# A change to a kernel

A Trainium2 kernel in Tile. Each change is traced through the code before it is run; then its result is given, and at the end why.

## The inputs

From the reference program:

~~~python
D_MODEL = 1024
BATCH = 1
SEQ = 512
DEPTH = 2
DEC_BATCH = 1
DEC_SEQ = 1024
PAST_LEN = 128
N_MIXERS = 2
N_A_LAYERS = (DEPTH + 1) // 2
N_B_LAYERS = DEPTH // 2
A_HEADS = 8
A_Q_LORA = 384
A_KV_LORA = 256
A_NOPE = 128
A_ROPE = 64
A_V = 128
A_WIDTH = A_HEADS * A_V
A_IN = A_Q_LORA + A_KV_LORA + A_ROPE + A_WIDTH
ROPE_THETA = 10000.0
Q_BLOCK = 128
B_WIDTH = 2 * D_MODEL
B_GROUPS = 8
B_GROUP_DIM = B_WIDTH // B_GROUPS
B_CHUNK = 128
B_IN = 3 * B_WIDTH
RMS_EPS = 1e-6
LN_EPS = 1e-5
kernel_name = "hybrid_mla_gmlp_encoder"
_first_inputs = setup_inputs
_narrow_inputs = setup_inputs
~~~

The reference program's inputs, by name, type and shape:

~~~text
x_prompt: float32 [1, 512, 1024]
x_sample: float32 [1, 1024, 1024]
norm_g: float32 [2, 1024]
final_g: float32 [1024]
a_w_in: float32 [1, 1024, 1728]
a_q_norm: float32 [1, 384]
a_kv_norm: float32 [1, 256]
a_w_q_up: float32 [1, 384, 1536]
a_w_kv_up: float32 [1, 256, 2048]
a_w_out: float32 [1, 1024, 1024]
b_w_in: float32 [1, 1024, 6144]
b_ln_g: float32 [1, 2048]
b_ln_b: float32 [1, 2048]
b_w_s: float32 [1, 8, 128, 128]
b_b_s: float32 [1, 8, 128]
b_w_out: float32 [1, 2048, 1024]
~~~

## The kernel

This version passes the check below. Parts that the changes do not touch are left out, as marked.

~~~python
from contextlib import ExitStack
import numpy as np
import concourse.bass as bass
import concourse.tile as tile
from concourse import mybir
from concourse.masks import make_identity
F32 = mybir.dt.float32
F32R = mybir.dt.float32r
AF = mybir.ActivationFunctionType
ALU = mybir.AluOpType
AX = mybir.AxisListType
D = 1024
KD = D // 128
# ... lines 14 to 18 left out
C = 512
V_NG0, V_NG1, V_FG, V_QG, V_KVG, V_LG, V_LB = 0, 8, 16, 24, 27, 29, 45
N_VEC = 61
H = 384
LEFT = ("A11", "A12", "S2", "S1", "S3", "S4", "A22")
BANK = "XYXZXZX"
PV = 28
class Weights:
# ... lines 27 to 32 left out
    def _load(self, i):
# ... lines 34 to 38 left out
        t = self.pool.tile([128, 1024], F32, tag="w_raw", bufs=3, name="w_raw")
# ... lines 40 to 42 left out
    def _split(self, i):
        made = self.made.pop(i, None)
        raw, n = made(*self.raw.pop(i, ())) if made else self.raw.pop(i)
        hi = self.pool.tile([128, 1024], F32R, tag="w_hi", bufs=3, name="w_hi")
        lo = self.pool.tile([128, 1024], F32R, tag="w_lo", bufs=3, name="w_lo")
        self.nc.scalar.copy(hi[:, :n], raw[:, :n])
# ... lines 49 to 69 left out
def trunk_kernel(tc, A):
# ... lines 71 to 74 left out
    def open_pool(name, side="left", **kw):
        es_p = ExitStack()
        p = es_p.enter_context(tc.tile_pool(
            name=name, bufs=1, side=side, reuse_waits="tile", **kw))
        opened[name] = es_p
        return p
    def close_pool(name):
        opened.pop(name).close()
    srcs = {}
    for i in range(14):
        srcs["wa", i] = A["wa"][i]
# ... lines 86 to 90 left out
    for G in range(2):
# ... lines 92 to 100 left out
    def step(fn, *keys):
        prog.append((keys, fn))
    st = {}
    def mm_tile(name="mm"):
        return st["ps"].tile([128, C], F32, tag=st["mm"], bufs=4, name=name)
    def big_tile(name="big"):
        return st["ps"].tile([128, 2 * C], F32, tag="big", bufs=2, name=name)
    def tmp(name="tmp", dtype=F32):
        return st["tp"].tile([128, C], dtype, tag="tmp", bufs=5, name=name)
# ... lines 110 to 115 left out
    def split(hi, lo, src):
        act.copy(hi, src)
# ... lines 118 to 122 left out
    def token_pow(ms, n_feat, eps, n=4):
        dve.tensor_scalar(out=ms[:, :n], in0=ms[:, :n], scalar1=1.0 / n_feat, scalar2=eps,
                          op0=ALU.mult, op1=ALU.add)
        r = st["tp"].tile([128, 4], F32, tag="rstd", bufs=4, name="rstd")
        pool_e.tensor_tensor(out=r[:, :n], in0=ms[:, :n], in1=st["mhalf"][:, :n], op=ALU.pow)
        return r
    def ms_tile():
        return st["tp"].tile([128, 4], F32, tag="ms", bufs=2, name="ms")
    def split_tmp(src):
        t = tmp("sh", F32R), tmp("sl", F32R)
# ... lines 133 to 135 left out
        ps = mm_tile("ps_n")
# ... lines 137 to 139 left out
    def norm_r(parts, n_feat, eps=RMS_EPS):
        ps = ones_mm(parts)
        dg = tmp("dg")
# ... lines 143 to 146 left out
    def norm_d(r):
        dg = tmp("dg")
# ... lines 149 to 152 left out
        ps = mm_tile("ps_st")
# ... lines 154 to 159 left out
        ps = mm_tile("ps_bc")
# ... lines 161 to 164 left out
    def sq_acc(acc, src, first, on_dve=False):
        if first:
            s = acc
        elif st["acc_n"] == 4:
            s = st["ap"].tile([128, C], F32, tag="sq", bufs=2, name="sq")
        else:
            s = tmp("sq")
# ... lines 172 to 177 left out
    def vec(i):
        return st["vec"][:, i:i + 1]
    def new_acc():
        return st["ap"].tile([128, C], F32, tag="acc", bufs=st["acc_n"], name="acc")
    def setup():
        st["W"] = Weights(nc, open_pool("w", side="right"), srcs, order, 1, 3)
        st["ps"], st["mm"] = open_pool("psum", space=bass.MemoryType.PSUM), "mm"
        const = open_pool("const")
        st["tp"] = open_pool("tmp")
        st["dram"] = open_pool("dram", space=bass.MemoryType.DRAM)
        st["ident"] = const.tile([128, 128], F32, name="ident")
        make_identity(nc, st["ident"])
        ones = tmp("ones")
        dve.memset(ones[:, :128], 1.0)
        st["onesr"] = const.tile([128, 128], F32R, name="onesr")
        act.copy(st["onesr"], ones[:, :128])
# ... lines 194 to 198 left out
        st["vec"] = const.tile([128, N_VEC], F32, name="vec")
        nc.sync.dma_start(out=st["vec"], in_=A["vec"])
        st["const"] = const
        act.copy(st["mhalf"], st["mhalf"])
        for g in range(3):
            for k in range(KD):
                st["x1d", g, k] = st["dram"].tile([128, C], F32, name=f"x1_{g}_{k}")
# ... lines 206 to 208 left out
    def ksl(k):
        return slice(k * 128, (k + 1) * 128)
    class AIn:
        def __init__(self, b, n_ch):
            self.b, self.n_ch = b, n_ch
        def open_in(self, side):
            st["ip", self.b] = st["ap"] = open_pool("in" + self.b, side=side)
# ... lines 216 to 218 left out
        def load_split(self, k, c, sq_on_dve=False):
            b, ip = self.b, st["ip", self.b]
            acc = st["acc", b, c]
            x = tmp("x")
            nc.sync.dma_start(out=x, in_=xsrc(b, k, c))
            hi = ip.tile([128, C], F32R, name=f"h_hi{k}_{c}")
            lo = ip.tile([128, C], F32R, name=f"h_lo{k}_{c}")
            act.activation(out=hi, in_=x, func=AF.Copy, scale=vec(V_NG0 + k))
            dve.scalar_tensor_tensor(
                out=lo, in0=x, scalar=vec(V_NG0 + k), in1=hi.bitcast(F32),
# ... lines 229 to 231 left out
        def stats0(self, c):
            st["n0", self.b, c] = split_tmp(st.pop(("acc", self.b, c)))
        def stats1(self, c):
            if self.b == "s":
                st["r0", self.b, c] = rstd_of(st.pop(("acc", self.b, c)), D)
            else:
                r = norm_r(st.pop(("n0", self.b, c)), D)
                st["n1", self.b, c] = norm_d(r)
        def stats2(self, c):
            if self.b == "s":
                bc = bcast_rstd(st.pop(("r0", self.b, c)))
            else:
                bc = ones_mm(st.pop(("n1", self.b, c)))
            t = st["ip", self.b].tile([128, C], F32, name=f"rbc{c}")
            act.copy(t, bc)
            st["rbc", self.b, c] = t
        def mm(self, f, c):
            wh, wl = st["W"].get(("wa", f))
            ps = mm_tile()
            mm3(ps, [(wh[:, ksl(k)], wl[:, ksl(k)], *st["h", self.b, k, c]) for k in range(KD)])
            st["aps", self.b, f, c] = ps
        def evac(self, f, c):
            b, n_ch = self.b, self.n_ch
            ps = st.pop(("aps", b, f, c))
            rbc = st["rbc", b, c]
            cc = slice(c * C, (c + 1) * C)
            if f < 5:
                if c == 0:
                    st["raw", b, f] = st["gp", b].tile(
                        [128, n_ch * C], F32, tag="g", bufs=8, name="raw")
                raw = st["raw", b, f][:, cc]
                dve.tensor_tensor(out=raw, in0=ps, in1=rbc, op=ALU.mult)
# ... lines 264 to 267 left out
            elif f == 5:
                kr = tmp("kr")
                dve.tensor_tensor(out=kr, in0=ps, in1=rbc, op=ALU.mult)
                cos, sin = tmp("cos"), tmp("sin")
                nc.sync.dma_start(out=cos, in_=A["cos"][:, cc])
                nc.sync.dma_start(out=sin, in_=A["sin"][:, cc])
                u = tmp("rope")
# ... lines 275 to 284 left out
            else:
                if c == 0:
                    st["gate", b, f - 6] = st["gp", b].tile(
                        [128, n_ch * C], F32, tag="g", bufs=8, name="gate")
                t = tmp("gt")
                dve.tensor_tensor(out=t, in0=ps, in1=rbc, op=ALU.mult)
                act.activation(out=st["gate", b, f - 6][:, cc], in_=t, func=AF.Silu)
        def lat0(self, kv, c):
            st["l0", self.b, kv, c] = split_tmp(st.pop(("lacc", self.b, bool(kv), c)))
        def lat1(self, kv, c):
            n = 256 if kv else 384
            if self.b == "s":
                st["l1", self.b, kv, c] = rstd_of(st.pop(("lacc", self.b, bool(kv), c)), n)
            else:
                st["l1", self.b, kv, c] = norm_d(norm_r(st.pop(("l0", self.b, kv, c)), n))
        def lat2(self, kv, c):
            b = self.b
            bc = (bcast_rstd if b == "s" else ones_mm)(st.pop(("l1", b, kv, c)))
            cc = slice(c * C, (c + 1) * C)
            for f in (3, 4) if kv else (0, 1, 2):
                raw = st["raw", b, f][:, cc]
                dve.scalar_tensor_tensor(out=raw, in0=raw, scalar=vec(V_QG + f), in1=bc,
# ... lines 307 to 312 left out
    def a_in_s():
        a = AIn("s", 2)
        def begin():
            st["gp", "s"] = open_pool("gates", side="right")
            st["lp", "s"] = open_pool("lats", side="right")
            st["krp", "s"] = open_pool("krs")
            a.open_in("left")
            W = st["W"]
            st["w0"] = [[W.pool.tile([128, 1024], F32R, tag="w_" + x, bufs=3, name="w0" + x)
                         for x in ("hi", "lo")] for _ in range(3)]
# ... lines 323 to 333 left out
        def k_step(k, c):
            def fn():
                if c == 0:
                    raw = st["W"].pool.tile([128, 384], F32, tag="w_raw", bufs=3, name="w0raw")
                    nc.sync.dma_start(out=raw, in_=A["wa0"][k])
                a.load_split(k, c, sq_on_dve=(c == 0))
                if c == 0:
                    for f in range(3):
                        split(st["w0"][f][0][:, ksl(k)], st["w0"][f][1][:, ksl(k)], raw[:, ksl(f)])
                if c == 1 and k == 0:
                    t = [big_tile(), big_tile()]
                    for f in range(3):
                        st["aps", "s", f, 1] = t[f // 2][:, (f % 2) * C:(f % 2 + 1) * C]
                if c == 0 or k < 4:
                    for f in range(3):
                        mm_part(f, c, [k])
                elif k == 7:
                    for f in range(3):
                        mm_part(f, c, range(4, 8))
            return fn
        for k in range(KD):
            step(k_step(k, 0))
        for k in range(KD):
# ... lines 357 to 375 left out
        for f in range(3, 14):
            for c in range(2):
                step(lambda f=f, c=c: a.mm(f, c), ("wa", f))
# ... lines 379 to 382 left out
        step(lambda: close_pool("ins"))
    def a_in_p(first):
        a = AIn("p", 1)
        def begin():
            close_pool("lats")
            a.open_in("right")
        prep = [begin] + [lambda k=k: a.load_split(k, 0) for k in range(KD)]
        prep.append(lambda: a.stats0(0))
        def begin2():
            close_pool("krs")
            st["gp", "p"] = open_pool("gatep")
            st["lp", "p"] = st["krp", "p"] = open_pool("latp")
# ... lines 395 to 403 left out
        steps = []
        for f in range(14):
            if f == 12:
                steps += first
            steps.append((lambda f=f: a.mm(f, 0), ("wa", f)))
            steps += [(e,) for e in extra.get(f, [])]
            if f >= 2:
                steps.append((lambda f=f: a.evac(f, 0),))
        return prep, steps
    def attention(b, n_ch):
# ... lines 414 to 416 left out
        def begin():
            ap = st["at", b] = open_pool("att" + b)
# ... lines 419 to 421 left out
        def p_k(h, c):
            def fn():
                wh, wl = st["W"].get(("wh", h))
                ps = mm_tile()
                cc = slice(c * C, (c + 1) * C)
                mm3(ps, [(wh[:, ksl(3 + k)], wl[:, ksl(3 + k)],
                          st["lat", b, 3 + k][0][:, cc], st["lat", b, 3 + k][1][:, cc])
                         for k in range(2)])
                if c == 0:
                    st["k", h] = [st["at", b].tile([128, T], F32R, tag="k" + x, bufs=2, name="k" + x)
                                  for x in "hl"]
                split(st["k", h][0][:, cc], st["k", h][1][:, cc], ps)
            return fn, ("wh", h)
        def p_q(h, c):
            def fn():
                wh, wl = st["W"].get(("wh", h))
                ps = mm_tile()
                cc = slice(c * C, (c + 1) * C)
                mm3(ps, [(wh[:, ksl(k)], wl[:, ksl(k)],
                          st["lat", b, k][0][:, cc], st["lat", b, k][1][:, cc])
                         for k in range(3)])
                st["q", h, c] = [st["at", b].tile([128, C], F32R, tag="q" + x, bufs=2, name="q" + x)
                                 for x in "hl"]
                split(st["q", h, c][0], st["q", h, c][1], ps)
            return fn, ("wh", h)
        def p_qr(p, c):
            cc = slice(c * C, (c + 1) * C)
            def f1():
# ... lines 450 to 454 left out
                qx, qs = st["qx"], st["qs"] = tmp("qx"), tmp("qs")
                act.copy(qx, ps)
# ... lines 457 to 463 left out
            def f3():
                qr = st["qx"]
                dve.tensor_tensor(out=qr, in0=qr, in1=st["qs"], op=ALU.add)
                for e in range(2):
                    t = st["at", b].tile([128, C], F32R, tag="qr", bufs=2 + n_ch, name="qr")
                    s, o = 64 * e, 64 * (1 - e)
                    act.copy(t[s:s + 64], qr[s:s + 64])
# ... lines 471 to 474 left out
        def p_v(p, i):
            def fn():
                wh, wl = st["W"].get(("wp", p))
                ps = mm_tile()
                for e in range(2):
                    tt = ksl(2 * i + e)
                    mm3(ps[:, e * 256:(e + 1) * 256],
                        [(st["lat", b, 3 + k][0][:, tt], st["lat", b, 3 + k][1][:, tt],
                          wh[:, 384 + k * 256:640 + k * 256], wl[:, 384 + k * 256:640 + k * 256])
                         for k in range(2)])
                t = [st["at", b].tile([128, 2, 256], F32R, tag=f"v{x}{i}", bufs=1, name="v" + x)
                     for x in "hl"]
                split(t[0].rearrange("p a b -> p (a b)"), t[1].rearrange("p a b -> p (a b)"), ps)
                st["v", p, i] = t
            return fn, ("wp", p)
        def scores(i):
# ... lines 491 to 493 left out
            for j2 in range(2):
# ... lines 495 to 497 left out
                cc = slice(kc * C, (kc + 1) * C)
# ... lines 499 to 506 left out
        def softmax1(i):
            s = st["s", i]
            sm = st["at", b].tile([128, 4, ns], F32, tag="sm", bufs=4, name="sm")
# ... lines 510 to 513 left out
            pt = st["at", b].tile([128, ns, T], F32, tag="p", bufs=2, name="p")
# ... lines 515 to 524 left out
        def transp(i):
            pt = st.pop(("p", i))[0].rearrange("p a b -> p (a b)")
            out = []
            for hf in range(2):
                ps = mm_tile("pst")
                for j in range(4):
                    pe.transpose(ps[:, ksl(j)], pt[:, ksl(hf * 4 + j)], st["ident"])
                out.append(ps)
            st["pst", i] = out
        def transp_evac(i):
            for j2, ps in enumerate(st.pop(("pst", i))):
                hf, e = (j2, i % 2) if n_ch == 2 else (0, j2)
                if e == 0:
                    st["pt", hf] = [st["at", b].tile([128, 4, 256], F32R, tag=f"pt{x}{hf}", bufs=1,
                                                     name="pt" + x) for x in "hl"]
                hi, lo = (t[:, :, ksl(e)] for t in st["pt", hf])
                split(hi, lo, ps.rearrange("p (a b) -> p a b", a=4))
        def pv(ci):
# ... lines 543 to 545 left out
            mm3(ps, [(st["v", h // 2, kt // 2][0][:, kt % 2, oh],
                      st["v", h // 2, kt // 2][1][:, kt % 2, oh],
                      st["pt", kt // 4][0][:, kt % 4, :], st["pt", kt // 4][1][:, kt % 4, :])
                     for kt in range(4 * n_ch)])
# ... lines 550 to 588 left out
        def main(weave, filler):
# ... lines 590 to 592 left out
            for i in range(n + 2):
                pc = pieces.get(i, [])
                if i >= n and filler:
                    step(*filler.pop(0))
# ... lines 597 to 625 left out
            step(lambda: close_pool("att" + b))
        return first, main
    class AOut:
        def __init__(self, b, n_ch, g0):
            self.b, self.n_ch, self.g0 = b, n_ch, g0
        def split_go(self, h, c):
            t = [st["go_pool"].tile([128, C], F32R, name=f"go{x}{h}") for x in "hl"]
            cc = slice(c * C, (c + 1) * C)
            split(t[0], t[1], st["gate", self.b, h][:, cc])
            st["go", self.b, h, c] = t
        def out(self, f, c):
            g = self.g0 + c
            x = tmp("x")
# ... lines 639 to 641 left out
            mm3(ps, [(wh[:, ksl(k)], wl[:, ksl(k)], *st["go", self.b, k, c]) for k in range(KD)])
# ... lines 643 to 647 left out
        def stats0(self, c):
            g = self.g0 + c
            st["n1", g] = split_tmp(st.pop(("acc1", g)))
        def stats(self, c):
            g = self.g0 + c
            r = norm_r(st.pop(("n1", g)), D)
            pool_e.tensor_copy(st["r1"][:, 4 * g:4 * g + 4], r)
    def b_setup():
        bp = st["b2"] = open_pool("b2", side="right")
# ... lines 657 to 660 left out
        st["h2a"] = open_pool("h2a", side="right")
        st["hq"] = open_pool("hq", side="right")
    def b_dram():
        dp = st["dram"]
        for vu in range(2):
            st["Sv", vu] = dp.tile([128, 4, 4, C], F32, name=f"sv{vu}")
        for i in range(16):
            st["Su", i] = dp.tile([128, 4, C], F32, name=f"su{i}")
        for k in range(KD):
            st["yd", k] = dp.tile([128, C], F32, name=f"yd{k}")
        for G in range(2):
            st["v2d", G] = dp.tile([128, 6, 2048], F32, name=f"v2d{G}")
            for d in range(16):
                st["sd", G, d] = dp.tile([128, 2 * H], F32, name=f"sd{G}_{d}")
    def b_bias(i):
        def fn():
            rs = mm_tile("rs")
            ones = tmp("ones")[:, :128]
            dve.memset(ones, 1.0)
            pe.matmul(rs, ones, st["wsT"][:, i * 4:(i + 1) * 4, :].rearrange("p a b -> p (a b)"),
                      start=True, stop=True)
            bs = tmp("bs")
            nc.sync.dma_start(out=bs, in_=A["bs"][:, i * C:(i + 1) * C].to_broadcast([128, C]))
            for j in range(8):
                d = 8 * i + j
                o = ksl(j // 2)
                dve.scalar_tensor_tensor(out=st["R"][:, d, :], in0=rs[:, o], scalar=vec(V_LB + d),
                                         in1=bs[:, o], op0=ALU.mult, op1=ALU.add)
        return fn
    def sums(o, x11, x12, x21, x22):
        for r, a, b, op in ((1, x21, x22, ALU.add), (0, o[1], x11, ALU.subtract),
# ... lines 692 to 707 stand in the diff
        vu, j = divmod(2 * n, PV)
        i, kt = divmod(j, 4)
        s, blk = AT[LEFT[i]]
        t = st["Sv", vu] if s else A["wv"][vu]
        return t[:, blk, kt:kt + 2, :].rearrange("p a b -> p (a b)")
    def bv_parts(G, q):
        hi, lo = st["W"].get(("bv", G, q // 2))
        o = slice(q % 2 * C, q % 2 * C + C)
        return hi[:, o], lo[:, o]
    def bu_src(G, n, j):
# ... lines 718 to 724 left out
        def m1(t, _):
            x = st["a", n, 1] = t
            o = [st["ws"].tile([128, 1024], F32, tag="su", bufs=4, name="su") for _ in range(2)]
            p = [t[:, h * C:(h + 1) * C] for t in o for h in range(2)]
            y = st.pop(("a", n, 0))
# ... lines 730 to 736 left out
        if j == 2:
            return None, lambda: (st.pop(("su", n)), 1024)
        return None, lambda: (st.pop(("a", n, 1))[:, C:], C)
# ... lines 740 to 742 left out
    def bu_parts(G, n, i):
        o = slice(PLACE[i][1] * C, PLACE[i][1] * C + C)
        return [t[:, o] for t in st["W"].get(bu_key(G, n, i))]
    def b_prep(G):
        Q = {}
        def load():
            for k in range(4):
                Q[k] = st["hq"].tile([128, 4, H], F32, name=f"hQ{k}")
                for j in range(2):
                    t0, t1 = 2 * H * G, 2 * H * (G + 1)
                    while t0 < t1:
                        g, o = divmod(t0, C)
                        h, q = divmod(t0 - 2 * H * G, H)
                        n = min(C - o, H - q, t1 - t0)
                        nc.sync.dma_start(out=Q[k][:, j + 2 * h, q:q + n],
                                          in_=st["x1d", g, k + 4 * j][:, o:o + n])
                        t0 += n
        def rb0(h):
            def fn():
                dg = tmp("dg")[:, :H]
                r = st["r1"][:, 6 * G + 3 * h:6 * G + 3 * h + 3]
                dve.tensor_tensor(out=dg.rearrange("p (a b) -> p a b", a=3),
                                  in0=st["ident"].unsqueeze(1).to_broadcast([128, 3, 128]),
                                  in1=r.unsqueeze(2).to_broadcast([128, 3, 128]), op=ALU.mult)
                t = tmp("sh", F32R), tmp("sl", F32R)
                split(t[0][:, :H], t[1][:, :H], dg)
                st["n2", h] = t
            return fn
        def rb1(h):
            def fn():
                a, b = st.pop(("n2", h))
                ps = mm_tile("ps_n")
# ... lines 775 to 782 stand in the diff
            hl = [t[:, j * H:(j + n) * H].rearrange("p (a b) -> p a b", a=n) for t in st[dst, k]]
            split(hl[0], hl[1], src)
        def first(k):
            def fn():
                q = Q[k]
# ... lines 788 to 794 stand in the diff
                split_to(k, "ga", 0, q[:, 0:2, :])
            return fn
        def second(k):
            def fn():
                q = Q[k]
                dve.tensor_tensor(out=q[:, 2, :], in0=q[:, 3, :], in1=q[:, 2, :], op=ALU.subtract)
                dve.tensor_tensor(out=q[:, 0, :], in0=q[:, 2, :], in1=q[:, 0, :], op=ALU.add)
                split_to(k, "ga", 2, q[:, 0:1, :])
            return fn
        def third(k):
            def fn():
                q = Q[k]
                x = tmp("t1")[:, :H].unsqueeze(1)
                dve.tensor_tensor(out=x, in0=q[:, 3:4, :], in1=q[:, 0:1, :], op=ALU.subtract)
                split_to(k, "ga", 3, x)
            return fn
        def fourth(k):
            def fn():
                q = Q[k]
                st["gb", k] = [st["h2b"].tile([128, 3 * H], F32R, tag=f"gb{e}{k}", bufs=1, name="gb" + e)
                               for e in "hl"]
                split_to(k, "gb", 0, q[:, 2:4, :])
            return fn
        def fifth(k):
            def fn():
                q = Q[k]
                dve.tensor_tensor(out=q[:, 1, :], in0=q[:, 1, :], in1=q[:, 0, :], op=ALU.subtract)
                split_to(k, "gb", 2, q[:, 1:2, :])
            return fn
        return [load] + [rb0(0), rb0(1), rb1(0), rb1(1)], [
            [f(k) for k in range(4)] for f in (first, second, third, fourth, fifth)]
    def right(i, k, o=slice(0, H)):
        t, j = (st["ga", k], i) if i < 4 else (st["gb", k], i - 4)
        return [a[:, j * H + o.start:j * H + o.stop] for a in t]
    def bank(role):
        return st["ps"].tile([128, C], F32, tag="x" if role == "X" else "y", bufs=4, name=role)
    def chain3(ps, lhs, rhs, first, last):
        (lh, ll), (rh, rl) = lhs, rhs
        pe.matmul(ps, lh, rh, start=first, stop=False, skip_group_check=True)
        pe.matmul(ps, lh, rl, start=False, stop=False, skip_group_check=True)
        pe.matmul(ps, ll, rh, start=False, stop=last, skip_group_check=True)
    def gather(i, ps, keep, new, n, sink):
        X, Y, Z = (ps.get(r) for r in "XYZ")
        def held(src):
            t = new("t")[:, :n]
            act.copy(t, src[:, :n])
# ... lines 841 to 843 left out
        elif i == 1:
            sink(0, 0, keep.pop("t1"), Y[:, :n])
# ... lines 846 to 849 left out
        elif i == 4:
            sink(1, 1, keep.pop("t5"), X[:, :n])
        elif i == 5:
            sink(0, 1, keep.pop("t2"), Z[:, :n])
        else:
            sink(1, 0, None, X[:, :n])
    def b_v(G):
        out = []
        for vu in range(2):
            banks = [{} for _ in range(3)]
            keeps = [{} for _ in range(3)]
            def sink_of(j, vu=vu):
                def sink(fi, th, held, ps):
                    tt, fc = 3 * th + j, 2 * vu + fi
                    if ("bn", tt) not in st:
                        st["bn", tt] = st["pv"].tile([128, 4, 6], F32, tag=f"bn{tt}", bufs=1, name="bn")
                    c = st["pv"].tile([128, C], F32, tag="c", bufs=5, name="c")
# ... lines 867 to 869 left out
                    act.activation(out=c, in_=ps, func=AF.Gelu)
                    dve.bn_stats(out=st["bn", tt][:, fc, :], in_=c)
                    nc.sync.dma_start(out=st["v2d", G][:, tt, fc * C:(fc + 1) * C], in_=c)
                return sink
            def new(_):
                return st["pv"].tile([128, C], F32, tag="t", bufs=4, name="t")
            for i in range(7):
                for k in range(4):
                    q = vu * PV + 4 * i + k
                    def fn(i=i, k=k, q=q, banks=banks, keeps=keeps, sink_of=sink_of, new=new):
                        w = bv_parts(G, q)
                        for j in range(3):
                            if k == 0 and i in (0, 1, 3):
                                banks[j][BANK[i]] = bank(BANK[i])
                            chain3(banks[j][BANK[i]], right(i, k, ksl(j)), w,
                                   k == 0 and i in (0, 1, 3), k == 3)
                        if k == 3:
                            for j in range(3):
                                gather(i, banks[j], keeps[j], new, C, sink_of(j))
                    out.append((fn, ("bv", G, q // 2)))
        def norm():
            mv = st["mv"]
            for tt in range(6):
                dve.bn_aggr(out=mv[:, tt, 0:2], in_=st.pop(("bn", tt)).rearrange("p a b -> p (a b)"))
            dve.tensor_scalar(out=mv[:, :6, 2], in0=mv[:, :6, 1], scalar1=LN_EPS, scalar2=None, op0=ALU.add)
            pool_e.tensor_tensor(out=mv[:, :6, 3], in0=mv[:, :6, 2], in1=st["mhalf"], op=ALU.pow)
        out.append((norm,))
# ... lines 897 to 909 stand in the diff
        def unit(n, func, outs, woven=()):
            banks, keep = {}, {}
            def sink(fi, th, held, ps):
                o = outs[fi]
                part = o[:, th * H:(th + 1) * H]
                if held is not None:
                    dve.tensor_tensor(out=part, in0=ps, in1=held, op=ALU.add)
                    if (fi, th) == (0, 1):
                        act.activation(out=o, in_=o, func=func)
                    elif fi:
                        act.activation(out=part, in_=part, func=func)
                else:
                    act.activation(out=part, in_=ps, func=func)
            for i in range(7):
                def fn(i=i):
                    wh, wl = bu_parts(G, n, i)
                    if i == 0:
                        for _ in range(2):
                            outs.append(st["pu"].tile([128, 2 * H], F32, tag="uo", bufs=6, name="uo"))
                    if i in (0, 1, 3):
                        banks[BANK[i]] = bank(BANK[i])
                    for k in range(4):
                        chain3(banks[BANK[i]][:, :H], (wh[:, ksl(k)], wl[:, ksl(k)]), right(i, k),
                               k == 0 and i in (0, 1, 3), k == 3)
# ... lines 934 to 940 stand in the diff
            def fn():
                d = 2 * p + e
                sv = st.pop("sv0", None) or new_sv()
                for h in range(2):
                    ps = bank("sv")
                    for j in range(3):
                        pe.matmul(ps[:, ksl(j)], st["vin", p][:, 3 * h + j, ksl(e)], st["wsT"][:, p, :],
                                  start=True, stop=True)
                    dve.scalar_tensor_tensor(
                        out=sv[:, h * H:(h + 1) * H].rearrange("p (a b) -> p a b", a=3),
                        in0=ps[:, :H].rearrange("p (a b) -> p a b", a=3),
                        scalar=vec(V_LG + d),
                        in1=st["R"][:, d:d + 1, :].to_broadcast([128, 3, 128]),
                        op0=ALU.mult, op1=ALU.add)
                dve.tensor_tensor(out=u[e], in0=sv, in1=u[e], op=ALU.mult)
            return fn
        def end(p, u, g):
            def fn():
                for e in range(2):
# ... lines 960 to 975 stand in the diff
            x = tmp("s")
            t0 = g * C
            while t0 < (g + 1) * C:
                G, o = divmod(t0, 2 * H)
                n = min(2 * H - o, (g + 1) * C - t0)
                nc.sync.dma_start(out=x[:, t0 - g * C:t0 - g * C + n], in_=st["sd", G, d][:, o:o + n])
                t0 += n
            hl = [st["pre"].tile([128, C], F32R, name=f"s{e}{d}") if d < pre else
                  st["po"].tile([128, C], F32R, tag="s" + e, bufs=24 if g else 15, name="s" + e)
                  for e in "hl"]
            split(hl[0], hl[1], x)
            st["sf", g, d] = hl
        return fn
    def b_out(g, extra, last):
        HC = C // 2
        ys = {}
        def fin0():
            st["f0"] = split_tmp(st.pop(("acc2", g)))
        def fin1():
            st["fr"] = norm_d(norm_r(st.pop("f0"), D))
        def fin2():
            bc = ones_mm(st.pop("fr"))
            if g == 0:
                st["bc0"] = st["hq"].tile([128, C], F32, name="bc0")
                act.copy(st["bc0"], bc)
# ... lines 1001 to 1008 stand in the diff
        def scale_out(bc, o):
            for f in range(KD):
                y = ys[f // 4][:, f % 4, o]
                dve.scalar_tensor_tensor(out=y, in0=y, scalar=vec(V_FG + f), in1=bc,
                                         op0=ALU.mult, op1=ALU.mult)
                nc.sync.dma_start(out=A["y"][f][:, g * C + o.start:g * C + o.stop], in_=y)
        def half_norm(hf, sq):
            ps = mm_tile("ps_st")
            for j in range(2):
                js = ksl(2 * hf + j)
# ... lines 1019 to 1024 left out
        def half_scale(hf):
            r = st.pop("hr")
            ps = mm_tile("ps_bc")
            for j in range(2):
                pe.matmul(ps[:, ksl(j)], r[:, j:j + 1].to_broadcast([128, 128]),
                          st["ident"], start=True, stop=True)
            scale_out(ps[:, :HC], slice(hf * HC, hf * HC + HC))
        def out(f, u, key, o):
            n = o.stop - o.start
            wh, wl = st["W"].get(key)
            if u == 0:
                st["ops", f] = mm_tile()
                st["xr", f] = tmp("xr")
                nc.sync.dma_start(out=st["xr", f][:, :n], in_=st["x1d", g, f][:, o])
            ps = st["ops", f][:, :n]
            for kk in range(KD):
                k = 8 * u + kk
                sh, sl = (t[:, o] for t in st["sf", g, k])
                pe.matmul(ps, wh[:, ksl(kk)], sh, start=(k == 0), stop=False)
                pe.matmul(ps, wh[:, ksl(kk)], sl, start=False, stop=False)
                pe.matmul(ps, wl[:, ksl(kk)], sh, start=False, stop=(k == 15))
            if u == 1:
                if g == 0:
                    y = tmp("y")
                elif f // 4 not in ys:
                    ys[f // 4] = st["po"].tile([128, 4, C], F32, tag="y", bufs=4, name="y")
# ... lines 1051 to 1055 left out
                if n == C:
                    sq_acc(st["acc2", g], y, f == 0)
                    if g == 0:
                        nc.sync.dma_start(out=st["yd", f], in_=y)
                    return
                sq = tmp("sq")[:, :n]
                act.activation(out=sq, in_=y, func=AF.Square)
                hf = o.start // HC
                if (f, hf) in ((6, 0), (7, 1)):
                    a = st["acc2", g][:, o]
                    pool_e.tensor_tensor(out=a, in0=a, in1=sq, op=ALU.add)
                else:
                    st["hsq"] = sq
        todo = [(f, "wbo", slice(0, C)) for f in range(KD)]
        if last:
# ... lines 1071 to 1077 stand in the diff
                if i == 8:
                    step((lambda: half_norm(0, st["hsq"])) if u == 0 else lambda: half_scale(0))
                for e in extra[:1]:
                    step(e)
                extra = extra[1:]
# ... lines 1083 to 1089 stand in the diff
    a_in_s()
    first_s, main_s = attention("s", 2)
    first_p, main_p = attention("p", 1)
    steps(first_s)
# ... lines 1094 to 1100 stand in the diff
        st["go_pool"] = st["ap"] = open_pool("outs0", side="right")
        st["acc_n"] = 2
    step(open_out0)
    weave = [(2 + i, lambda i=i: out_s.split_go(i, 0)) for i in range(KD)]
    main_p(weave, [(lambda f=f: out_s.out(f, 0), ("wao", f)) for f in range(2)])
    def open_out1():
# ... lines 1107 to 1115 stand in the diff
    for f in range(KD):
# ... lines 1117 to 1125 stand in the diff
                step(lambda: st.update(go_pool=st["op"]))
# ... lines 1127 to 1133 stand in the diff
    def open_prep():
        close_pool("outs0")
        close_pool("gates")
        b_setup()
        st["ap"], st["acc_n"] = st["hq"], 1
    step(open_prep)
    head, kinds = b_prep(0)
    rest = sum(kinds[1:], [])
    woven = [[lambda: out_s.stats(1), head[0]], head[1:3], head[3:5]] + [[f] for f in kinds[0]] + [rest[:2]]
    for f in range(KD):
        step(lambda f=f: out_p.out(f, 0), ("wao", f))
# ... lines 1145 to 1147 left out
    def open_b():
        close_pool("outp")
        close_pool("gatep")
        close_pool("psum")
        st["ps"], st["mm"] = open_pool("psumb", space=bass.MemoryType.PSUM), "y"
    def open_in():
        st["pre"] = open_pool("pre")
        st["h2b"] = open_pool("h2b")
        st["pv"] = open_pool("pv")
    def open_ug(G):
        close_pool("pv")
        st["pu"] = open_pool("pu")
    def open_su(G):
        close_pool("hq")
        if G == 0:
            st["ws"] = open_pool("ws", side="right")
    def open_out(G):
        close_pool("pu")
        close_pool("h2b")
        if G == 0:
            close_pool("ws")
            st["hq"] = open_pool("hq", side="right")
        else:
            close_pool("h2a")
            close_pool("b2")
        st["po"] = open_pool("po")
        st["ap"], st["acc_n"] = st["po"] if G else st["hq"], 1 + G
    def close_out():
# ... lines 1176 to 1182 stand in the diff
            step(*s)
            if rest:
                step(rest.pop(0))
            if i in late:
                step(late[i])
# ... lines 1188 to 1206 stand in the diff
        for k in keys:
            pass
    seq, live = [], []
    inst = {}
    prog2 = []
    for keys, fn in prog:
        ks = []
        for k in keys:
            if k not in live:
                live.append(k)
                if len(live) > 4:
                    live.pop(0)
# ... lines 1219 to 1225 left out
    for keys, fn in prog2:
# ... lines 1227 to 1234 left out
    for name in list(opened)[::-1]:
        close_pool(name)
# ... lines 1237 to 1243 left out
def _layout(I):
# ... lines 1245 to 1249 left out
    A["xs"] = I["x_sample"][0].T.reshape(KD, 128, TS)
    A["xp"] = I["x_prompt"][0].T.reshape(KD, 128, TP)
# ... lines 1252 to 1255 left out
    A["wa"] = np.stack([flat(kp(wi[:, f * 128:(f + 1) * 128])) for f in range(14)])
# ... lines 1257 to 1279 left out
    A["vec"] = np.concatenate([v.reshape(-1, 128).T for v in (
# ... lines 1281 to 1284 left out
def kernel(**inputs):
# ... lines 1286 to 1291 left out
    A["y"] = nc.dram_tensor("y", (KD, 128, TS + TP), F32, kind="ExternalOutput").ap()
# ... lines 1293 to 1297 left out
~~~

## The check

Each version is built for the chip and then run in the instruction-level simulator with its race detector on. The run must end, and the outputs must be finite and agree with the reference within bounds. A version can fail by a data race, a semaphore race, a deadlock, NaN or inf, wrong values, a read of memory that it has not written, or a refusal by the build. The simulator fills memory that was never written with NaN and refuses most reads of bytes that still belong to an earlier tile. Tile gives a tile its slot at its first write; tiles of one tag take their slots in the order in which the code first writes them, while other ready work may be reordered; a deadlock over slots is found when the kernel is built.

## Change 1, to the kernel above

~~~diff
--- before.py
+++ after.py
@@ -692,16 +692,18 @@
                             (2, x11, x21, ALU.subtract), (3, x12, o[0], ALU.subtract)):
             dve.tensor_tensor(out=o[r], in0=a, in1=b, op=op)
     def w_sums(u):
-        def fn():
-            vu, kt, hf = u // 8, u // 2 % 4, u % 2
-            o = slice(hf * 256, hf * 256 + 256)
-            t = st["ws"].tile([128, 4, 256], F32, tag="ws", bufs=2, name="ws")
+        vu, kt, hf = u // 8, u // 2 % 4, u % 2
+        o = slice(hf * 256, hf * 256 + 256)
+        def load():
+            t = st["wsum", u] = st["ws"].tile([128, 4, 256], F32, tag="ws", bufs=3 - vu, name="ws")
             nc.sync.dma_start(out=t, in_=A["wv"][vu][:, :, kt, o])
+        def make():
+            t = st.pop(("wsum", u))
             for r, a, b, op in ((3, 2, 3, ALU.add), (2, 0, 2, ALU.subtract),
                                 (0, 3, 0, ALU.subtract), (1, 1, 0, ALU.subtract)):
                 dve.tensor_tensor(out=t[:, r, :], in0=t[:, a, :], in1=t[:, b, :], op=op)
             nc.sync.dma_start(out=st["Sv", vu][:, :, kt, o], in_=t)
-        return fn
+        return load, make
     AT = {"A11": (0, 0), "A12": (0, 1), "A22": (0, 3),
           "S2": (1, 0), "S4": (1, 1), "S3": (1, 2), "S1": (1, 3)}
     def bv_src(n):
@@ -775,8 +777,8 @@
                 pe.matmul(ps[:, :H], st["onesr"], a[:, :H], start=True, stop=False)
                 pe.matmul(ps[:, :H], st["onesr"], b[:, :H], start=False, stop=True)
                 if h == 0:
-                    st["rbc1"] = st["hq"].tile([128, 2, H], F32, name="rbc")
-                act.copy(st["rbc1"][:, h, :], ps[:, :H])
+                    st["rbc1", G] = st["pre" if G else "hq"].tile([128, 2, H], F32, name="rbc")
+                act.copy(st["rbc1", G][:, h, :], ps[:, :H])
             return fn
         def split_to(k, dst, j, src):
             n = src.shape[1]
@@ -788,7 +790,7 @@
                 for j in range(2):
                     dve.scalar_tensor_tensor(
                         out=q[:, j:j + 3:2, :], in0=q[:, j:j + 3:2, :],
-                        scalar=vec(V_NG1 + k + 4 * j), in1=st["rbc1"],
+                        scalar=vec(V_NG1 + k + 4 * j), in1=st["rbc1", G],
                         op0=ALU.mult, op1=ALU.mult)
                 st["ga", k] = [st["h2a"].tile([128, 4 * H], F32R, tag=f"ga{e}{k}", bufs=1, name="ga" + e)
                                for e in "hl"]
@@ -897,13 +899,14 @@
         return out
     def b_ug(G, early):
         def load_v(p):
+            v = st["vin", p] = st["pu"].tile([128, 6, 256], F32, tag="vin", bufs=2, name="vin")
+            nc.sync.dma_start(out=v, in_=st["v2d", G][:, :, p * 256:(p + 1) * 256])
+        def norm_v(p):
             def fn():
-                v = st["pu"].tile([128, 6, 256], F32, tag="vin", bufs=2, name="vin")
-                nc.sync.dma_start(out=v, in_=st["v2d", G][:, :, p * 256:(p + 1) * 256])
+                v = st["vin", p]
                 for tt in range(6):
                     dve.tensor_scalar(out=v[:, tt, :], in0=v[:, tt, :], scalar1=st["mv"][:, tt, 0:1],
                                       scalar2=st["mv"][:, tt, 3:4], op0=ALU.subtract, op1=ALU.mult)
-                st["vin", p] = v
             return fn
         def new(_):
             return st["pu"].tile([128, H], F32, tag="t", bufs=4, name="t")
@@ -934,7 +937,8 @@
                     gather(i, banks, keep, new, H, sink)
                 step(fn, bu_key(G, n, i))
                 for s in woven[i:i + 1]:
-                    step(s)
+                    if s:
+                        step(s)
         def new_sv():
             return st["pu"].tile([128, 2 * H], F32, tag="sv", bufs=2, name="sv")
         def mix(p, u, e):
@@ -960,16 +964,15 @@
                     dve.tensor_tensor(out=u[e], in0=u[e], in1=g[e], op=ALU.mult)
                     nc.sync.dma_start(out=st["sd", G, 2 * p + e], in_=u[e])
             return fn
-        step(load_v(0))
-        step(lambda: st.update(sv0=new_sv()))
+        step(lambda: (load_v(0), st.update(sv0=new_sv())))
         for p in range(8):
             u, g = [], []
-            unit(2 * p, AF.Gelu, u)
+            unit(2 * p, AF.Gelu, u, ((), (), norm_v(0)) if p == 0 else ())
             if p < 7:
-                step(load_v(p + 1))
+                step(lambda p=p: load_v(p + 1))
             for e in range(2):
                 step(mix(p, u, e))
-            unit(2 * p + 1, AF.Silu, g, early if p == 7 else ())
+            unit(2 * p + 1, AF.Silu, g, early if p == 7 else ((), (), norm_v(p + 1)))
             step(end(p, u, g))
     def s_load(g, d, pre=0):
         def fn():
@@ -1001,8 +1004,10 @@
             else:
                 scale_out(bc, slice(0, C))
         def fin3(f):
-            y = tmp("y")
-            nc.sync.dma_start(out=y, in_=st["yd", f])
+            st["yl", f] = tmp("y")
+            nc.sync.dma_start(out=st["yl", f], in_=st["yd", f])
+        def fin4(f):
+            y = st["yl", f]
             dve.scalar_tensor_tensor(out=y, in0=y, scalar=vec(V_FG + f), in1=st["bc0"],
                                      op0=ALU.mult, op1=ALU.mult)
             nc.sync.dma_start(out=A["y"][f][:, :C], in_=y)
@@ -1071,7 +1076,7 @@
             lo, hi = slice(0, HC), slice(HC, C)
             todo[6:] = [(6, "wbo", lo), (7, "wbo", lo), (7, "wbo", hi), (6, "wbo2", hi)]
         todo = [(i, *t, u) for i, t in enumerate(todo) for u in range(2)]
-        todo[1], todo[2] = todo[2], todo[1]
+        todo[:6] = todo[0:6:2] + todo[1:6:2]
         for i, f, nm, o, u in todo:
                 key = (nm, f, u)
                 step(lambda a=(f, u, key, o): out(*a), key)
@@ -1083,7 +1088,7 @@
         if last:
             step(lambda: half_norm(1, st["hsq"]))
             step(lambda: half_scale(1))
-        return [fin0, fin1, fin2] + [lambda f=f: fin3(f) for f in range(KD if g == 0 else 0)]
+        return [fin0, fin1, fin2], [[lambda f=f, fn=fn: fn(f) for f in range(KD)] for fn in (fin3, fin4)]
     def steps(lst):
         for s in lst:
             step(*s)
@@ -1094,7 +1099,26 @@
     prep_p, mm_p = a_in_p(first_p)
     weave = [(57 + (0 if i == 0 else min(1 + (i - 1) * 6 // 8, 7)), f) for i, f in enumerate(prep_p)]
     main_s(weave, [mm_p[0], mm_p[2]])
-    steps(mm_p[1:2] + mm_p[3:])
+    def open_sums():
+        if ("v2d", 0) not in st:
+            b_dram()
+        st["ws"] = open_pool("ws", side="right")
+    def sums_at(n, us):
+        if 0 <= n < len(us):
+            step(w_sums_of[us[n]][0])
+        if 0 <= n - 2 < len(us):
+            step(w_sums_of[us[n - 2]][1])
+    w_sums_of = [w_sums(u) for u in range(16)]
+    n = 0
+    for s in mm_p[1:2] + mm_p[3:]:
+        step(*s)
+        if len(s) > 1 and s[1][0] == "wa":
+            if n == 0:
+                step(open_sums)
+            sums_at(n, range(8))
+            if n == 9:
+                step(lambda: close_pool("ws"))
+            n += 1
     out_s, out_p = AOut("s", 2, 0), AOut("p", 1, 2)
     def open_out0():
         close_pool("inp")
@@ -1107,9 +1131,7 @@
         close_pool("latp")
         st["op"] = open_pool("outp")
         st["go_pool"] = open_pool("outs1")
-        st["ws"] = open_pool("ws")
-        b_dram()
-    sums_v = [w_sums(u) for u in range(16)]
+        open_sums()
     step(open_out1)
     for h in range(KD):
         step(lambda h=h: out_s.split_go(h, 1))
@@ -1117,9 +1139,9 @@
         for c in range(2):
             if f > 1 or c:
                 step(lambda f=f, c=c: out_s.out(f, c), ("wao", f))
-                for _ in range(2 if f in (3, 4) and c else 1):
-                    if sums_v:
-                        step(sums_v.pop(0))
+                sums_at(2 * f + c - 3, range(8, 16))
+                if 2 * f + c == 13:
+                    step(lambda: close_pool("ws"))
             if f == 7:
                 step(lambda: out_s.stats0(0)) if c == 0 else step(lambda: out_s.stats(0))
             if f == 2 and c == 0:
@@ -1127,7 +1149,6 @@
             if f > 1 and c or f > 5:
                 step(lambda i=(f - 2 if c else f): out_p.split_go(i, 0))
     def end_out_s():
-        close_pool("ws")
         close_pool("outs1")
     step(end_out_s)
     step(lambda: out_s.stats0(1))
@@ -1176,7 +1197,9 @@
         close_pool("po")
         close_pool("pre")
     step(open_b)
-    late = {1: lambda: out_p.stats0(0), 5: lambda: out_p.stats(0), 33: b_bias(0), 37: b_bias(1)}
+    head, kinds = b_prep(1)
+    late = {1: lambda: out_p.stats0(0), 5: lambda: out_p.stats(0), 33: b_bias(0), 37: b_bias(1),
+            41: lambda: (head[1](), head[2]()), 45: lambda: (head[3](), head[4]())}
     for G in range(2):
         step(open_in)
         for i, s in enumerate(b_v(G)):
@@ -1188,19 +1211,23 @@
             if i == 30:
                 step(lambda G=G: open_su(G))
         step(lambda G=G: open_ug(G))
-        npre = (1, 3)[G]
+        npre = (0, 3)[G]
         b_ug(G, [s_load(G, d, npre) for d in range(npre)])
         step(lambda G=G: open_out(G))
-        for d in range(npre, 16):
+        for d in range(npre, 8):
             step(s_load(G, d, npre))
+        tail = [lambda i=i, G=G: [s_load(G, d)() for d in range(i, i + 4)] for i in (8, 12)]
         if G == 0:
-            head, kinds = b_prep(1)
-            fin = b_out(0, [lambda: (head[0](), head[1](), head[2]())] + head[3:] + sum(kinds[:3], []), False)
+            fin, yio = b_out(0, tail + head[:1] + sum(kinds[:3], []), False)
             rest = sum(kinds[3:], [])
             step(close_out)
             late = {2 + 2 * i: f for i, f in enumerate(fin)}
+            for f in range(KD):
+                late[7 + 2 * f] = yio[0][f]
+                late[12 + 2 * f] = yio[1][f]
         else:
-            fin = b_out(1, [s_load(2, d) for d in range(16)], False)
+            pair = [lambda i=i: [s_load(2, d)() for d in (i, i + 1)] for i in (0, 2)]
+            fin, _ = b_out(1, tail + pair + [s_load(2, d) for d in range(4, 16)], False)
             b_out(2, fin, True)
     order = []
     for keys, _ in prog:
~~~

### Trace

1. Hunks in order.
 - `w_sums`: split into `load` and `make`, tag `ws`, bufs `3 - vu`, new name `("wsum", u)`.
 - `rb1`/`first`: rbc is keyed by G, and for G=1 it lives in pool `pre`.
 - `load_v`/`norm_v`: split, tag `vin`, bufs 2.
 - `unit`: skips empty woven entries.
 - Start of `b_ug`: one combined step, with `norm_v` woven in at i=2.
 - `fin3`/`fin4`: split, tmp tile `("yl", f)`.
 - `todo[:6]`: reordered to three u=0 steps, then three u=1 steps.
 - `b_out` returns two lists.
 - Sums scheduled in two halves, with pool `ws` opened and closed twice on the right.
 - `late` gains 41 and 45.
 - `npre` goes from (1, 3) to (0, 3). Loads d=8..15 become two `tail` groups inside `b_out`.

2. `w_sums`. Does each `make` find its load? `sums_at(n, us)` loads us[n] and makes us[n-2]. First half: n=0 loads u0, n=2 loads u2 and makes u0, n=9 makes u7, then `ws` closes. Three tiles are live at most, and bufs is 3 for vu=0. Of the 14 `wa` steps, two go to `main_s`, so n runs 0..11 and 9 is reached. Second half: index `2*f+c-3` is 0 at (1,1) and 9 at (6,0), and the close is at 13. With bufs 2, load u10 waits for the store of u8, whose `make` sits after that load in the code. That load is a DMA, and `make(u8)` depends only on load u8 plus the slot-free DVE work. The sync queue order is load u8, load u9, load u10 (waits on store u8), store u8. If the two were forced into code order on that queue, the store would sit behind the waiting load.

3. Correction to step 2: the slot is given at first write, and other ready work may move ahead of a write that has no slot. `make(u8)` and its store are ready before load u10 gets a slot, and both are of other tiles, so the scheduler can place them first. No cycle of dependencies exists there: store u8 needs only load u8.

4. DRAM names. `open_sums` calls `b_dram()` only when `("v2d", 0)` is absent, so `Sv` is created once and before the first `make`. Space for `ws`: 3 × 4 KiB = 12 KiB beside pools whose sizes are partly left out, so the total cannot be formed.

5. rbc for G=1. `late[41]` runs `rb0(0)`, `rb0(1)`, and `late[45]` runs both `rb1`, all in the G=0 `b_v`. `r1` columns 6..11 come from `stats` of g=1 and g=2, and the latter is at `late[5]`. Tmp tiles: dg, sh, sl, dg, sh, sl is six in five slots. The first dg dies at its split, so four stay held. `b_bias(1)` is at 37 and `rest` is used up by i=13, so the printed lines put no other tmp tile between. `pre` is opened in `open_in` and closed in `close_out`, after `first(k)` reads rbc inside `b_out(0)`. The extras there number 2+1+12 = 15, and there are 16 steps. Closed.

6. `vin`. `load_v(p+1)` comes before `mix(p)`, which reads vin p, so two tiles are live in two slots. `norm_v(0)` is woven into the first unit, ahead of `mix(0)`. `norm_v(p+1)` is woven into the second unit of p, ahead of `mix(p+1)`. For p=7 `early` is used. Every vin is normalized before its matmul.

7. `fin3`/`fin4`. Loads are at 7+2f and uses at 12+2f: f=0 at 7 and 12, f=3 at 13 and 18, f=7 at 21 and 26. Three are live, and `hq` (which holds `bc0`) closes at 30. `bc0` is written at 6. Closed.

8. `npre` = 0 for G=0. Which pool holds the split tiles? `st["pre"].tile(...) if d < pre else st["po"].tile([128, C], F32R, tag="s" + e, bufs=24 if g else 15, name="s" + e)`. This line stands outside every hunk. Before, d=0 went to `pre` and d=1..15 filled exactly 15 slots. Now `s_load(0, d, 0)` for d=0..7 and `s_load(0, d)` in `tail` for d=8..15 all go to `po`: 16 tiles each for `sh` and `sl`, in 15 slots. Does a slot come free for d=15?

9. Releases. `out(f, 0)` reads `sf` 0..7, and `out(f, 1)` reads 8..15, for every f in 0..7. A tile of d=0..7 is released only after `out(7, 0)`, and one of d=8..14 only after `out(7, 1)`. The sixteenth tile, d=15, is first written once d=0..14 have all 15 slots, so it waits at least for `out(7, 0)`.

10. Can `out(7, 0)` run before `out(0, 1)`, which reads d=15? Todo order is (0,0),(1,0),(2,0),(0,1),(1,1),(2,1),(3,0),... so in code order it cannot. If the scheduler moves PE work ahead, each `out(f, 0)` takes an `mm_tile()`, tag `y`, bufs 4. That tile is finished only by `out(f, 1)`, which needs k=15 (`stop=(k == 15)`). With f=0..3 holding four banks, f=4 needs one of these banks. That needs one of `out(0, 1)` to `out(3, 1)`, hence d=15, hence a slot, hence `out(7, 0)`. The `xr` tiles (tmp, bufs 5) bind the same way. The cycle closes under any order.

11. g=1 and g=2 share 24 slots: 13 tiles of g=1 (d=3..15) plus 16 of g=2 is 29. The 25th is g=2, d=11, which waits for g=1, d=3, released by `out(7, 0)` of `b_out(1)`. That step does not depend on any g=2 tile. No cycle here.

12. `todo[:6]` holds three PSUM tiles and three `xr` tiles, within 4 and 5.

13. Weighing. Sixteen tiles in fifteen slots, with every reader of the last one ahead of every release, is certain on every schedule and is met when the kernel is built. The `ws` load order of step 2 is at most possible, and would be of the same kind. The forecast is a deadlock over the `sh`/`sl` slots of `po` in `b_out(0)`.

Verdict before the run: it deadlocks (chance of passing: 4 in 100).

### Result

The version deadlocked.

~~~text
DeadlockException: Deadlock detected!
Tile sh_12125 (needed by I-12127, InstTensorCopy from kernel.py::117) is waiting for a slot of tag 'sh' (without tag= or offset=, a tile's tag is its name) of pool 'po' (bufs=15); all of that tag's slots are held by sh_11969, sh_11975, sh_11981, sh_11987, sh_11993, sh_11999, sh_12005, sh_12011, sh_12050, sh_12056, sh_12062, sh_12068, sh_12107, sh_12113, sh_12119.
Tile w_hi_12233 (needed by I-12235, InstTensorCopy from kernel.py::48) is waiting for a slot of tag 'w_hi' (without tag= or offset=, a tile's tag is its name) of pool 'w' (bufs=3); all of that tag's slots are held by w_hi_12074, w_hi_12131, w_hi_12192.
Tile w_raw_12273 (needed by I-12274, InstDMACopy from kernel.py::41) is waiting for a slot of tag 'w_raw' (without tag= or offset=, a tile's tag is its name) of pool 'w' (bufs=3); all of that tag's slots are held by w_raw_12129, w_raw_12190, w_raw_12231.
If the tiles on a line above must be live at the same time, raise bufs= for their tag or give some of them another tag.
  line 1320, in kernel: with tile.TileContext(nc) as tc:
~~~

## Trying a fix

Steps 8 to 10 found it. `sh_12125` is the d=15 tile of step 8; its fifteen holders are d=0..14: eight from the loop, four from the first tail group (12050 to 12068), three from the second (12107 to 12119). The `w_hi` and `w_raw` waits are likely queued behind it. Sixteen slots are needed.

~~~diff
--- before.py
+++ after.py
@@ -985,5 +985,5 @@
                 t0 += n
             hl = [st["pre"].tile([128, C], F32R, name=f"s{e}{d}") if d < pre else
-                  st["po"].tile([128, C], F32R, tag="s" + e, bufs=24 if g else 15, name="s" + e)
+                  st["po"].tile([128, C], F32R, tag="s" + e, bufs=24 if g else 16, name="s" + e)
                   for e in "hl"]
             split(hl[0], hl[1], x)
~~~

All sixteen pairs of g=0 get slots without a release, so the cycle is gone. `po` grows by 4 KiB to 64. In `b_out(0)`, `pre` falls from 4 to 3 KiB and `hq` loses the 3 KiB rbc, so these sum to the old total. The loads of g=1 and g=2 keep 24 slots, where step 11 holds. What remains is a hidden later fault, such as tmp pressure from the new weaving; passing is likelier than not. Chance of passing: 83 in 100.

The patched version passed the check.

The patched version passed, which confirms that the sixteenth slot removes the deadlock and that the pools still fit. It was not run on a chip. The patch cures the fault, adds no order and takes back no line of the change; it spends two more tiles of `po` at g=0. That the `w_hi` and `w_raw` waits queue behind the missing slot stays a likely reading, since the lines of `Weights` are left out. The space sum covers only the printed tiles.

## Why change 1 failed

A slot is held until its tile's last reader, so a tile that must be read before any holder is released needs a slot of its own. The rule fits the message and the statement of the check. Before the change `npre` was 1 for G=0, so d=0 lay in `pre` and fifteen slots were exactly enough. The build stops while the instructions are being ordered, so no program exists and nothing reaches a chip.

The trace in hindsight. The trace's forecast was right. Steps 8 to 10 decided it and hold, except for the `xr` tiles in step 10: the matmuls of `out(f, 0)` do not read them, so they do not hold back `out(7, 0)`. Step 13 says too much with "every reader of the last one ahead of every release": `out(7, 1)` also reads d=15 and comes after `out(7, 0)`, the last reader of d=0..7. That the first reader, `out(0, 1)`, is ahead of every release is enough for the cycle. Step 10 closed the cycle through four PSUM banks; the message names three `w_hi` slots instead, likely the nearer limit, and both lead to the same stop. Step 2's count of `wa` steps given to `main_s` rests on the left-out `extra` table, and step 4 left the space sum open; the patched version built and passed with both as they were. The message lists no `ws` tile, which agrees with step 3. The 29 tiles in 24 slots of step 11 stand unchanged in the patched version.

To carry over. When a change moves a tile from one pool to another through a threshold such as `npre`, recount the tiles against the `bufs` of the receiving tag, even if that line is outside the diff. If the count exceeds it, check for each tile beyond it whether a slot can be released without waiting for a reader of that tile.
